# A change to a kernel

A Trainium2 kernel in Tile. Each change is traced through the code before it is run; then its result is given, and at the end why.

## The inputs

From the reference program:

~~~python
D_MODEL = 1024
BATCH = 1
SEQ = 1024
DEPTH = 1
GLA_HEADS = 4
GLA_DK = D_MODEL // (2 * GLA_HEADS)
GLA_DV = D_MODEL // GLA_HEADS
GLA_RANK = 16
GLA_TAU = 16.0
GLA_CHUNK = 64
MLSTM_HEADS = 4
MLSTM_INNER = D_MODEL
MLSTM_DH = MLSTM_INNER // MLSTM_HEADS
MLSTM_CONV = 4
MLSTM_BLOCK = 4
MLSTM_NBLK = MLSTM_INNER // MLSTM_BLOCK
MLSTM_CHUNK = 64
FOX_HEADS = 8
FOX_DH = D_MODEL // FOX_HEADS
FOX_QBLOCK = 128
N_BRANCH = 3
D_FF = ((8 * D_MODEL // 3 + 255) // 256) * 256
FFN_CONV = 3
EPS = 1e-6
IN_SPLITS = (
    GLA_HEADS * GLA_DK, GLA_HEADS * GLA_DK, GLA_HEADS * GLA_DV, GLA_RANK, GLA_HEADS * GLA_DV,
    MLSTM_INNER, MLSTM_INNER,
    FOX_HEADS * FOX_DH, FOX_HEADS * FOX_DH, FOX_HEADS * FOX_DH, FOX_HEADS, FOX_HEADS * FOX_DH,
    N_BRANCH * D_MODEL,
)
N_IN = sum(IN_SPLITS)
kernel_name = 'hybrid_gla_mlstm_fox_convffn'
_first_inputs = setup_inputs
_narrow_inputs = setup_inputs
~~~

The reference program's inputs, by name, type and shape:

~~~text
x: float32 [1, 1024, 1024]
norm_mix: float32 [1, 1024]
w_in: float32 [1, 1024, 12312]
b_gate: float32 [1, 3, 1024]
gla_w_lr: float32 [1, 16, 512]
gla_b_lr: float32 [1, 512]
gla_norm: float32 [1, 1024]
mlstm_conv_w: float32 [1, 4, 1024]
mlstm_conv_b: float32 [1, 1024]
mlstm_wq: float32 [1, 256, 4, 4]
mlstm_wk: float32 [1, 256, 4, 4]
mlstm_wv: float32 [1, 256, 4, 4]
mlstm_w_i: float32 [1, 3072, 4]
mlstm_b_i: float32 [1, 4]
mlstm_w_f: float32 [1, 3072, 4]
mlstm_b_f: float32 [1, 4]
mlstm_skip: float32 [1, 1024]
mlstm_norm: float32 [1, 1024]
fox_b_f: float32 [1, 8]
w_branch: float32 [1, 3, 1024, 1024]
w_out: float32 [1, 1024, 1024]
norm_ffn: float32 [1, 1024]
ffn_w_up: float32 [1, 1024, 5632]
ffn_conv_w: float32 [1, 3, 5632]
ffn_conv_b: float32 [1, 5632]
ffn_w_down: float32 [1, 2816, 1024]
norm_final: float32 [1024]
~~~

## The kernel

This version passes the check below. Parts that the changes do not touch are left out, as marked.

~~~python
from contextlib import ExitStack
import concourse.bass as bass
import concourse.tile as tile
from concourse import mybir
F32 = mybir.dt.float32
F32R = mybir.dt.float32r
BF16 = mybir.dt.bfloat16
I32 = mybir.dt.int32
AF = mybir.ActivationFunctionType
ALU = mybir.AluOpType
PSUM = bass.MemoryType.PSUM
P = 128
T = 1024
D = 1024
KT = 8
NFF = 22
EPS = 1e-6
BIG = 1e30
COLS = {}
_n = 0
for _name, _count in (
    ("nm", 8), ("nf", 8), ("bg", 24), ("blr", 4), ("gn", 8), ("cw", 32), ("cb", 8),
    ("sk", 8), ("mn", 8), ("fw", 132), ("fb", 44), ("gb", 1), ("fxb", 1),
):
    COLS[_name] = _n
# ... lines 26 to 38 stand in the diff
        self.src, self.xc, self.post, self.name, self.nk = (src1, src2), xc, post, name, nk
        self.done, self.wide, self.acc, self.load = done, wide, acc, load
# ... lines 41 to 66 stand in the diff
            yield prev, 3
        yield j, 6
        if prev is not None:
            yield prev, 4
# ... lines 71 to 78 stand in the diff
            yield j, p
class Kern:
    def __init__(self, ctx, tc, a):
        self.ctx, self.tc, self.nc, self.a = ctx, tc, tc.nc, a
        self.written = set()
        self.const = ctx.enter_context(tc.tile_pool(name="const", bufs=1))
        self.dram = ctx.enter_context(tc.tile_pool(name="dram", bufs=1, space=bass.MemoryType.DRAM))
        self.psa = ctx.enter_context(tc.tile_pool(name="psa", bufs=4, space=PSUM))
        self.psg = ctx.enter_context(tc.tile_pool(name="psg", bufs=4, space=PSUM))
        self.big = ctx.enter_context(tc.tile_pool(name="big", bufs=1, reuse_waits="tile"))
        self.swp = ctx.enter_context(tc.tile_pool(name="swp", bufs=1, reuse_waits="tile"))
        self.raw2 = self.sums = None
    def setup(self):
        c, nc, a = self.const, self.nc, self.a
        cst = c.tile([P, 3, P], F32, name="cst")
        nc.sync.dma_start(out=cst, in_=a["consts"][:, 1:4, :])
        self.mposT, self.mneg, self.m01T = (cst[:, i, :] for i in range(3))
# ... lines 96 to 109 left out
        else:
            self.y_d = self.dram.tile([3, KT, P, T], F32, name="y_d")
        self.g_d = self.dram.tile([24, P, T], F32, name="g_d")
        for n, c in (("z_d", 8), ("gq_d", 4), ("gk_d", 4), ("r_d", 8), ("fq_d", 8), ("fk_d", 8), ("fo_d", 8),
                     ("xc_d", 8), ("gv_d", 8), ("fv_d", 8)):
            setattr(self, n, self.dram.tile([c, P, T], F32, name=n))
# ... lines 116 to 118 left out
        self.f_d = self.dram.tile([NFF, P, T], F32, name="f_d")
        self.glr_d = self.dram.tile([16, T], F32, name="glr_d")
        self.nf_d = self.dram.tile([8, T], F32, name="nf_d")
# ... lines 122 to 126 left out
    def group(self, g, dt, name):
        return self.big.tile([P, 4, 2, 512] if dt is F32R else [P, 4, T], dt, tag=f"g{g}", name=name)
# ... lines 129 to 145 left out
    def stream(self, xc):
# ... lines 147 to 156 left out
        yield from gla(0, 0)
        yield from gla(1, 0)
        self.xms = {}
        for h in range(4):
            def dst(m, h=h):
                if 2 * h + m not in self.xms:
                    self.xms[2 * h + m] = self.mp.tile([P, T], F32, tag="xm", name="xm", bufs=3)
# ... lines 164 to 170 left out
        for h in range(4):
            if h > 1:
                yield from gla(h, 0)
            yield from gla(h, 1)
# ... lines 175 to 184 left out
    def norm(self, x, pool, vec):
        nc = self.nc
        junk = pool.tile([P, D], BF16, tag="xs", name="junk", bufs=4)
# ... lines 188 to 199 left out
    def turn4(self, xs, k):
        ps = self.pa()
        for i, x in enumerate(xs):
            self.tr(ps[:, i * P:(i + 1) * P], x[:, k * P:(k + 1) * P])
        return ps
    def blocks0(self, xs, pool, gain):
        nc = self.nc
        b = {}
        for n, k in enumerate((0, 4, 1, 5, 2, 6, 3, 7)):
            ps = self.turn4(xs, k)
# ... lines 210 to 216 left out
    def put(self, xc, n, i, src, base, eng=None):
        if n not in xc:
            xc[n] = {}
            xc["t", n] = self.group(base[n], F32R, f"x{n}")
        t = xc["t", n][:, i, :, :]
        self.split(src, t[:, 0, :], t[:, 1, :], eng)
        xc[n][i] = (t[:, 0, :], t[:, 1, :])
    def blocks1(self, xs, b, pool, gain, xc, base, qtile, ttile):
        nc = self.nc
        t1, b22 = [], []
        for i in range(4):
            ps = self.turn4(xs, i)
            t = ttile(i)
            nc.vector.scalar_tensor_tensor(out=t, in0=ps, scalar=self.col(gain, i), in1=b[i],
                                           op0=ALU.mult, op1=ALU.subtract)
            t1.append(t)
            self.put(xc, 5, i, t, base)
        yield
        for i in range(4):
            ps = self.turn4(xs, 4 + i)
            q = qtile(i)
            nc.scalar.activation(q, ps, AF.Copy, scale=self.col(gain, 4 + i))
            b22.append(q)
            nc.vector.tensor_tensor(out=t1[i], in0=q, in1=t1[i], op=ALU.subtract)
# ... lines 241 to 251 stand in the diff
            self.put(xc, 4, i, b[4 + i], base)
        yield
    def start(self, pool, xc, stream):
        xs = []
        def load(tt):
            x = pool.tile([P, D], F32, tag="x", name="x", bufs=4)
            self.nc.sync.dma_start(out=x, in_=self.a["x"][tt * P:(tt + 1) * P, :])
            return x
        xs = [load(0)]
        self.ident = self.const.tile([P, P], F32, name="ident")
        self.nc.sync.dma_start(out=self.ident, in_=self.a["consts"][:, 0, :])
        xs += [load(tt) for tt in range(1, 4)]
        self.setup()
        xs = [self.norm(x, pool, i % 2) for i, x in enumerate(xs)]
        b = self.blocks0(xs, pool, "nm")
        xs = [load(tt) for tt in range(4, 8)]
# ... lines 268 to 282 stand in the diff
        wm = pool.tile([P, 8, 40], F32, name="wm")
        nc.sync.dma_start(out=wm, in_=self.a["w_misc"])
        wh = pool.tile([P, 8, 40], F32R, name="wmh")
        wl = pool.tile([P, 8, 40], F32R, name="wml")
        self.split(wm, wh, wl)
        glr = pool.tile([16, T], F32, name="glr")
        z = pool.tile([8, T], F32, name="fxz")
        e = pool.tile([8, T], F32, name="fxe")
        for hf in range(2):
            sl = slice(512 * hf, 512 * hf + 512)
            parts = [(n, 4 * kh) for n, kh in (((1, 0), (2, 1)), ((1, 0), (5, 0), (3, 1)))[hf]]
            ps = self.pa()
            for m, (n, k0) in enumerate(parts):
                for i in range(4):
                    xh, xl = xc[n][i]
                    k = k0 + i
                    first, last = m == 0 and i == 0, m == len(parts) - 1 and i == 3
                    self.mm(ps[0:40, :], wh[:, k, :], xh, first, False)
                    self.mm(ps[0:40, :], wh[:, k, :], xl, False, False)
                    self.mm(ps[0:40, :], wl[:, k, :], xh, False, last)
# ... lines 303 to 307 left out
        nc.vector.tensor_tensor_scan(e, self.ones[0:8, 0:1].broadcast_to([8, T]), z, 0.0,
# ... lines 309 to 317 left out
    def mx_post(self, mp, gx, pre):
# ... lines 319 to 337 left out
        for h in range(4):
# ... lines 339 to 345 left out
            for jj in range(2):
                j = 2 * h + jj
                while ("mx", j) not in self.written:
                    yield
                xm = self.xms.pop(j)
# ... lines 351 to 353 left out
                acc = mp.tile([P, T], F32, tag="acc", name="acc", bufs=2)
                nc.vector.tensor_scalar(acc, xm, self.col("cw", 24 + j), self.col("cb", j),
                                        op0=ALU.mult, op1=ALU.add)
                for tap in range(3):
                    s = 3 - tap
                    nc.vector.scalar_tensor_tensor(
                        out=acc[:, s:], in0=xm[:, :T - s], scalar=self.col("cw", 8 * tap + j),
# ... lines 361 to 376 left out
                for hf in (1, 0):
# ... lines 378 to 387 left out
                    halves.append((ah, al))
                nc.sync.dma_start(out=self.xc_d[j], in_=acc)
                yield
                for hf, (ah, al) in zip((1, 0), halves):
                    for w in range(2):
                        ps = self.pa()
                        for n, (b, x) in enumerate(((bh, ah), (bh, al), (bl, ah))):
# ... lines 395 to 404 left out
                    for n, (w, x) in enumerate(((uh, ah), (uh, al), (ul, ah))):
# ... lines 406 to 408 left out
    def mgate(self, mp, gx, pre, rcols, decb, mw_d):
# ... lines 410 to 468 left out
        for i, x in enumerate((am, em, wa)):
# ... lines 470 to 475 left out
    def mlstm(self, pool, rcols, decb, mw_d):
        nc, a = self.nc, self.a
        N = 32
        qks, vas, mbs, qss, Pms, kws, nums = ({} for _ in range(7))
        state = [None]
        def split2(src, name, bufs, eng=None):
            hi = pool.tile(list(src.shape), F32R, tag=f"{name}h", name=f"{name}h", bufs=bufs)
            lo = pool.tile(list(src.shape), F32R, tag=f"{name}l", name=f"{name}l", bufs=bufs)
# ... lines 484 to 506 left out
        def local(g):
            h, c = divmod(g, 8)
            qk = qks.pop(g)
# ... lines 510 to 523 left out
            nc.vector.scalar_tensor_tensor(out=Pm, in0=ps[:, 0:P], scalar=1.0 / 16.0, in1=mbs.pop(g)[:, 0, :],
                                           op0=ALU.mult, op1=ALU.mult)
            Pms[g] = split2(Pm, "Pm", 2)
        def carry(g):
            h, c = divmod(g, 8)
            vh, vl = vas.pop(g)
            Ph, Pl = Pms.pop(g)
            pi = self.pa()
            terms = []
            if c:
                C, Ch, Cl = state[0]
                qh, ql = qss.pop(g)
# ... lines 536 to 538 left out
            for n, (w, x) in enumerate(terms):
                self.mm(pi[:, 0:258], w, x, n == 0, n == len(terms) - 1)
            if c < 7:
                kh, kl = kws.pop(g)
# ... lines 543 to 559 left out
        def finish(hh):
            h, hf = divmod(hh, 2)
            num = nums.pop(hh)
# ... lines 563 to 599 left out
        for s in range(N + 2):
# ... lines 601 to 607 left out
            if 0 <= s - 2 < N:
                carry(s - 2)
                if (s - 2) % 4 == 3:
                    side.append(finish((s - 2) // 4))
# ... lines 612 to 615 left out
        while side:
            self.tick(side)
            yield
    def tick(self, side):
        for g in list(side):
            if next(g, self) is self:
# ... lines 622 to 624 left out
    def gla(self, pool):
# ... lines 626 to 631 left out
        halves, vs, os_, kms, qxs, kss, kts, ats = ({} for _ in range(8))
        S = pool.tile([P, 256], F32, name="S")
        state = [None]
        def split2(src, name, bufs, eng=None):
            hi = pool.tile(list(src.shape), F32R, tag=f"{name}h", name=f"{name}h", bufs=bufs)
            lo = pool.tile(list(src.shape), F32R, tag=f"{name}l", name=f"{name}l", bufs=bufs)
# ... lines 638 to 675 left out
        def values(hh):
            h, q = divmod(hh, 2)
            vs[hh] = [[pool.tile([P, 2, 256], F32R, tag=f"v{w}", name=f"v{w}", bufs=3) for w in "hl"] for _ in range(2)]
            for i in range(2):
# ... lines 680 to 688 left out
                for n, (vh, vl) in enumerate(vs[hh]):
                    self.split(ps[:, 2 * n:2 * n + 2, :], vh[:, :, sl], vl[:, :, sl])
        def prep(g):
            qi, ki, dec, _ = halves[g // 4]
            c = g % 4
            t0 = slice(c * P, c * P + 64)
            t1 = slice(c * P + 64, (c + 1) * P)
            kms[g] = km = pool.tile([P, P], F32, tag="km", name="km", bufs=2)
            nc.gpsimd.tensor_scalar(km[:, 0:64], ki[:, t0], dec[:, c, 0:1], None, op0=ALU.mult)
            nc.gpsimd.tensor_copy(out=km[:, 64:128], in_=ki[:, t1])
            if g % 8:
                qx = pool.tile([P, P], F32, tag="qx", name="qx", bufs=2)
                nc.gpsimd.tensor_copy(out=qx[:, 0:64], in_=qi[:, t0])
                nc.gpsimd.tensor_scalar(qx[:, 64:128], qi[:, t1], dec[:, c, 0:1], None, op0=ALU.mult)
# ... lines 703 to 706 left out
        def local(g):
            qi, ki, dec, _ = halves[g // 4]
# ... lines 709 to 711 left out
            self.mm(ps[:, 64:128], kms.pop(g), qi[:, c * P + 64:(c + 1) * P], True, True)
            nc.vector.copy_predicated(out=att[g % 2], mask=m01, data=ps[:, 0:128])
            ats[g] = split2(att[g % 2], "att", 2, nc.gpsimd)
            if g % 8 < 7:
                pt = self.pa()[:, 0:P]
                self.tr(pt, kss.pop(g))
                kts[g] = split2(pt, "kt", 2)
        def carry(g):
# ... lines 720 to 723 left out
            ah, al = ats.pop(g)
            terms = [(ah, vh), (ah, vl), (al, vh)]
            if c:
                qh, ql = qxs.pop(g)
                Sh, Sl = state[0]
                terms += [(qh, Sh), (ql, Sh), (qh, Sl)]
            for n, (w, x) in enumerate(terms):
                self.mm(po, w, x, n == 0, n == len(terms) - 1)
            if c < 7:
                pu = self.pa()[:, 0:256]
                kh, kl = kts.pop(g)
                for n, (w, x) in enumerate(((kh, vh), (kh, vl), (kl, vh))):
                    self.mm(pu, w, x, n == 0, n == 2)
                if c == 0:
                    nc.vector.tensor_copy(out=S, in_=pu)
                else:
                    nc.vector.scalar_tensor_tensor(out=S, in0=S, scalar=d12[:, c % 4:c % 4 + 1], in1=pu,
                                                   op0=ALU.mult, op1=ALU.add)
                state[0] = split2(S, "S", 1)
            o = pool.tile([P, 256], F32, tag="o", name="o", bufs=6)
            os_.setdefault(g // 4, []).append(o)
            nc.scalar.copy(out=o, in_=po)
        def finish(hh):
            h, hf = divmod(hh, 2)
            o = os_.pop(hh)
# ... lines 749 to 771 left out
        for _ in prologue(0):
            self.tick(side)
            yield
        while side:
            self.tick(side)
            yield
        for s in range(N + 2):
            if s < N:
                while s // 4 not in halves:
# ... lines 781 to 787 left out
            if 0 <= s - 2 < N:
                g = s - 2
                carry(g)
                if g % 4 == 3:
                    side.append(finish(g // 4))
                if g % 4 == 0 and g // 4 < 7:
                    side.append(values(g // 4 + 1))
            if s % 4 == PRO and s // 4 < 7:
                side.append(prologue(s // 4 + 1))
            self.tick(side)
            yield
        while side:
            self.tick(side)
            yield
    def fox(self, pool):
        nc = self.nc
        sc = float(128 ** -0.5)
        heads, vals, qs_, ogs, Ls, pts, pvs = ({} for _ in range(7))
        def load_k(h):
            self.need(("fk", h))
            nf = pool.tile([P, T], F32, tag="nf", name="nf")
            nc.sync.dma_start(out=nf, in_=self.nf_d[h, :].partition_broadcast(P))
            kh = pool.tile([P, T], F32R, tag="kh", name="kh")
            kl = pool.tile([P, T], F32R, tag="kl", name="kl")
# ... lines 812 to 816 left out
            heads[h] = (nf, kh, kl)
        def load_v(h):
            self.need(("fv", h))
            xs = []
            for q in range(2):
                x = pool.tile([P, 512], F32, tag="fin", name="fv", bufs=1)
                nc.sync.dma_start(out=x, in_=self.fv_d[h][:, 512 * q:512 * q + 512])
                xs.append(x)
# ... lines 825 to 827 left out
            for q, x in enumerate(xs):
# ... lines 829 to 835 left out
        def load_q(u):
# ... lines 837 to 842 left out
            nc.scalar.activation(qh, x, AF.Copy, scale=sc)
            nc.vector.scalar_tensor_tensor(out=ql, in0=x, scalar=sc, in1=qh.bitcast(F32),
                                           op0=ALU.mult, op1=ALU.subtract)
            qs_[u] = (qh, ql)
        def probs(u, g):
            h, p = u
            tb = 2 * p + g
            nf, kh, kl = heads[h]
# ... lines 851 to 855 left out
            nc.gpsimd.tensor_tensor(out=nfm, in0=nf[:, ts_], in1=self.mneg, op=ALU.add)
# ... lines 857 to 859 left out
            last = -3.0e38
            ns = 0
            for s0 in range(0, n, 512):
# ... lines 863 to 870 left out
                if e0 > s0:
                    parts.append((slice(s0, e0), nf[:, s0:e0]))
                if s0 <= tb * P < s1:
                    parts.append((ts_, nfm))
                for dst, add in parts:
                    nc.vector.tensor_tensor_reduce(
                        out=L[:, dst], in0=pl[:, dst.start - s0:dst.stop - s0], in1=add, scale=1.0,
                        scalar=last, op0=ALU.add, op1=ALU.max, accum_out=sm[:, ns:ns + 1])
                    last = sm[:, ns:ns + 1]
                    ns += 1
            w = (tb + 1) * P
            nc.vector.tensor_scalar(sm[:, 4:5], last, -1.0, None, op0=ALU.mult)
# ... lines 883 to 904 left out
        def mix(u, c):
            h, p = u
            vh, vl = vals[h]
            hi, lo = pts.pop((u, c))
# ... lines 909 to 929 left out
        side.append(load_v(0))
# ... lines 931 to 936 left out
        for n, u in enumerate(units):
# ... lines 938 to 940 left out
            steps = max(p + 2, 3)
            for i in range(steps):
                if p == 3 and h < 7:
                    if i == 0:
                        load_k(h + 1)
                    if i == 3:
                        side.append(load_v(h + 1))
                if i <= p:
                    turn(u, i)
                j = i - (steps - p - 1)
                if 0 <= j <= p:
                    mix(u, j)
# ... lines 953 to 958 left out
    def combos(self, n, block, xc, base, order, ytile, ttile, engs):
# ... lines 960 to 966 left out
        for p in order:
            for i in range(n):
# ... lines 969 to 978 left out
                    engs[p].tensor_tensor(out=src, in0=src, in1=b, op=ALU.subtract)
                elif p == 6:
                    b = load(1, i, 1)
                    src = ts[i]
                    engs[p].tensor_tensor(out=src, in0=b, in1=src, op=ALU.subtract)
                elif p == 7:
                    src = load(0, i, 0)
                    engs[p].tensor_tensor(out=src, in0=ts[i], in1=src, op=ALU.subtract)
                else:
                    src = load(1, i, 0)
                    engs[p].tensor_tensor(out=src, in0=src, in1=ts[i], op=ALU.subtract)
                due.append((p, i, src))
                if len(due) > LAG:
                    q, m, t = due.pop(0)
                    self.put(xc, q, m, t, base)
                yield
# ... lines 995 to 1001 stand in the diff
            pool, mg = env["late"], env["mg"]
            j = 2 * p + m
            sl = slice(512 * (1 - hf), 512 * (1 - hf) + 512)
            th = pool.tile([P, 512], F32, tag="gth", name="gth", bufs=2)
            nc.sync.dma_start(out=th, in_=self.g_d[8 * b + j][:, sl])
            if y is not None:
                t = x if (m, hf) == (1, 1) else y
                nc.vector.tensor_tensor(out=t, in0=x, in1=y, op=ALU.add)
                x = t
            o = mg[j // 4][:, j % 4, sl]
            nc.vector.scalar_tensor_tensor(out=th if n else o, in0=th, scalar=1.0, in1=x, op0=ALU.add, op1=ALU.mult)
            if n:
                nc.gpsimd.tensor_tensor(out=o, in0=o, in1=th, op=ALU.add)
        def kept(nm):
            return env["late"].tile([P, 512], F32, tag="s5", name=nm, bufs=4) if nm == "s5" else None
        return Job(a["w_br"][8 * b + 2 * p], a["w_br"][8 * b + 2 * p + 1], xc, post, "br", wide=True, kept=kept)
    def out_job(self, env, p, xc, rows, done):
        nc = self.nc
        def load(job):
            mg = env["mg"]
            for i in range(2):
                rows[2 * p + i] = r = self.raw_tile(job, "x2")
                nc.sync.dma_start(out=r, in_=self.a["x"][(2 * p + i) * P:(2 * p + i + 1) * P, :])
            return [mg[kh][:, :, (2 * p + i) * P:(2 * p + i + 1) * P] for i in range(2) for kh in range(2)]
        def acc(m, hf, b):
            o = rows[2 * p + m][:, 512 * hf:512 * hf + 512]
            nc.vector.scalar_tensor_tensor(out=o, in0=b, scalar=0.5, in1=o, op0=ALU.mult, op1=ALU.add)
        return Job(None, None, xc, None, "wo", wide=True, acc=acc, load=load, done=lambda: done(p))
    def wsplit(self, a, nm):
        hi = self.swp.tile([P, 512], F32R, tag="sh", name=f"{nm}h", bufs=4)
        lo = self.swp.tile([P, 512], F32R, tag="sl", name=f"{nm}l", bufs=4)
        self.split(a, self.like(hi, a), self.like(lo, a))
        return hi, lo
    def like(self, t, a):
# ... lines 1036 to 1044 stand in the diff
            self.mm(bank, wh[:, ks], xh, start and k == 0, False, True)
            self.mm(bank, wh[:, ks], xl, False, False, True)
            self.mm(bank, wl[:, ks], xh, False, k == n - 1, True)
    def raw_tile(self, job, name):
        if job.second:
            return self.raw2.tile([P, T], F32, tag="raw2", name=name, bufs=4)
        return self.swp.tile([P, T], F32, tag="raw", name=name, bufs=4)
    def load_w(self, job):
        if job.load is not None:
            job.raw = job.load(job)
            return
        H = P * job.nk
        raw = []
        for src in job.src:
            r = self.raw_tile(job, f"{job.name}_raw")
            self.nc.sync.dma_start(out=r[:, 0:2 * H] if len(src.shape) == 2 else
                                   r[:, 0:2 * H].rearrange("p (j t) -> p j t", t=P), in_=src)
            raw.append(r)
        job.raw = [raw[i][:, H * k:H * k + H] for i in range(2) for k in range(2)]
    def prep(self, job, p):
        a11, a12, a21, a22 = job.raw
# ... lines 1066 to 1072 stand in the diff
            self.nc.gpsimd.tensor_tensor(out=t, in0=a, in1=b, op=op)
            return t
        place = job.sum1 if job.inplace and p != 5 else None
        if p == 1:
            src = a11
        elif p == 2:
            src = a12
        elif p == 4:
            src = a22
        elif p == 5:
            src = job.sum1 = comb(None, a21, a22, ALU.add, "sum1")
        elif p == 6:
            src = job.sum2 = comb(place, job.sum1, a11, ALU.subtract, "sum2")
        elif p == 7:
            src = comb(place, a11, a21, ALU.subtract, "sum3")
        else:
            src = comb(place, a12, job.sum2, ALU.subtract, "sum4")
        job.w[p] = self.wsplit(src, f"w{p}")
    def compute(self, job, p):
        nc, post, acc = self.nc, job.post, job.acc
        x = job.xc[p]
        def bank():
            return self.pa() if job.wide else self.pg()
        def keep(b, nm):
            t = job.kept(nm) if job.kept is not None else None
            if t is None:
                t = self.swp.tile([P, 512], F32, tag="sc", name=nm, bufs=4)
            nc.scalar.copy(out=t, in_=b)
            return t
        if p == 1:
            job.x = self.pg()
        elif p == 5:
            job.z = bank()
        elif p == 2:
# ... lines 1107 to 1113 stand in the diff
            elif p == 6 or p == 3:
                acc(0, 1, b)
            elif p == 5 or p == 7:
                acc(1, 1, b)
            elif p == 4:
                acc(1, 0, b)
        elif p == 1:
            job.s1 = keep(b, "s1")
        elif p == 5:
            job.s5 = keep(b, "s5")
        elif p == 6:
            job.u2 = keep(b, "u2")
        elif p == 2:
            post(0, 0, job.s1, b)
        elif p == 3:
            post(0, 1, job.u2, b)
        elif p == 7:
# ... lines 1131 to 1133 left out
        if p == 4 and job.done is not None:
            job.done()
        for f in job.after.get(p, ()):
            f()
    def gemms(self, seq):
        due = []
        while True:
            while len(due) <= AHEAD:
                nxt = next(seq, None)
                if nxt is None:
                    break
                job, p = nxt
                if job.raw is None:
                    self.load_w(job)
                self.prep(job, p)
                due.append(nxt)
            if not due:
                return
            self.compute(*due.pop(0))
            yield
    def to_tiles(self, outs):
        nc = self.nc
        def post(m, hf, x, y):
            dst = outs(m)[:, 512 * hf:512 * hf + 512]
            if y is None:
# ... lines 1159 to 1162 left out
    def to_dram(self, kinds):
        nc, st = self.nc, self.stp
        def post(m, hf, x, y):
# ... lines 1166 to 1169 left out
            if y is not None:
                nc.vector.tensor_tensor(out=t, in0=x, in1=y, op=ALU.add)
                src = t
            if kind == "raw":
                if y is None:
                    nc.scalar.copy(out=t, in_=x)
            elif kind == "tanh":
                if arg is None:
# ... lines 1178 to 1180 left out
            elif kind == "silu":
                th = t if y is None else x if (m, hf) == (1, 1) else y
# ... lines 1183 to 1186 left out
    def row_norm(self, pool, x, tt):
# ... lines 1188 to 1190 left out
        nc.sync.dma_start(out=self.x2_d[tt], in_=x)
# ... lines 1192 to 1194 left out
    def ffn_jobs(self, xc, tiles, bg):
        nc, a = self.nc, self.a
        def act(j, pool, ua, ug):
            cs = []
            for u, m in ((ua, j), (ug, NFF + j)):
                c = pool().tile([P, T], F32, tag="c", name="c", bufs=3)
                nc.scalar.activation(c, u, AF.Identity, scale=self.col("fw", 88 + m), bias=self.col("fb", m))
                yield
                for tap in range(2):
                    s = 2 - tap
                    nc.vector.scalar_tensor_tensor(out=c[:, s:], in0=u[:, :T - s], scalar=self.col("fw", 44 * tap + m),
                                                   in1=c[:, s:], op0=ALU.mult, op1=ALU.add)
                    yield
                cs.append(c)
            ca, cg = cs
            th = pool().tile([P, T], F32, tag="fth", name="fth", bufs=1)
# ... lines 1211 to 1217 left out
        for j in range(NFF):
# ... lines 1219 to 1223 left out
            def done(j=j, us=us):
                bg.append(act(j, lambda: tiles.pool, us[0], us[1]))
            yield Job(a["w_up"][j], a["w_up"][NFF + j], xc, self.to_tiles(dst), "up", done=done, wide=True)
    def down_job(self, p, k0, nk, acc, wait, xc):
        nc = self.nc
        def add(m, hf, b):
            def run():
                o = acc[2 * p + m][:, 512 * hf:512 * hf + 512]
                nc.vector.tensor_tensor(out=o, in0=o, in1=b, op=ALU.add)
            if 2 * p + m in acc:
                run()
            else:
                assert hf == 0 and m == 0
                wait.append(run)
        src = [self.f_d[k0:k0 + nk, :, (2 * p + m) * P:(2 * p + m + 1) * P].rearrange("j p t -> p j t")
               for m in range(2)]
        return Job(src[0], src[1], xc, None, "dn", nk=nk // 2, wide=True, acc=add)
    def finish(self, pool, x, tt, nfin):
        nc = self.nc
        junk = self.swp.tile([P, D], BF16, tag="ws", name="junk", bufs=3)
        sm = pool.tile([P, 3], F32, tag="fsm", name="fsm", bufs=3)
        nc.scalar.activation(junk, x, AF.Square, accum_out=sm[:, 0:1])
        self.rsqrt(sm[:, 2:3], sm[:, 0:1], 1.0 / D, sm[:, 1:2], 1)
        nc.vector.scalar_tensor_tensor(out=x, in0=x, scalar=sm[:, 2:3], in1=nfin, op0=ALU.mult, op1=ALU.mult)
# ... lines 1248 to 1265 stand in the diff
        stage = ctx.enter_context(ExitStack())
        right = ctx.enter_context(ExitStack())
        left = ctx.enter_context(ExitStack())
        cmb = ctx.enter_context(ExitStack())
        order = (1, 0, 2)
        xc = {}
        env = {}
        rows = {}
        V, G = nc.vector, nc.gpsimd
        def ytile():
            return env["cmb"].tile([P, 512], F32, tag="yb", name="yb", bufs=4)
        def ttile(i):
            return env["cmb"].tile([P, 512], F32, tag=f"T{i}", name="T")
        def wide(jobs):
            for p, j in enumerate(jobs):
                j.second, j.inplace = p > 1, True
            return jobs
        def branch_blocks(b):
            return lambda kh, i, hf: k.y_d[b, 4 * kh + i][:, 512 * (1 - hf):512 * (1 - hf) + 512]
        def dn_blocks(k0, nk):
            return lambda kh, i, hf: a["w_dn"][k0 + kh * (nk // 2) + i][:, 512 * hf:512 * hf + 512]
# ... lines 1287 to 1289 left out
        def sequence():
            ins = list(k.stream(xc))
            gemm = []
            for n, b in enumerate(order):
                x = {}
                jobs = wide([k.merge_job(env, n, b, p, x) for p in range(4)])
                gemm.append((jobs, list(rounds(jobs)), x, branch_blocks(b), {5: V, 6: V, 7: V, 4: V} if n else {5: G, 6: G, 7: G, 4: G}))
            x = {}
            jobs = wide([k.out_job(env, p, x, rows, ready.append) for p in range(4)])
            seq = [(jobs[i], p) for h in ((0, 1), (2, 3)) for p in (1, 2) for i in h]
            seq += list(rounds(jobs, (5, 6)))
            seq += list(rounds(jobs[0:2], (3, 7, 4))) + list(rounds(jobs[2:4], (3, 7, 4)))
            gemm.append((jobs, seq, x, out_blocks, {5: G, 6: G, 7: G, 4: G}))
            bases, m = [], 0
            for _ in gemm:
                bases.append({p: ROLL_BR[(m + i) % 5] for i, p in enumerate(ROUND)})
                m += 7
            def pieces():
# ... lines 1308 to 1323 stand in the diff
                if job is not None:
                    yield job, p
        with ExitStack() as top:
            k.stp = stage.enter_context(pool("stp", side="right"))
            stream = k.gemms(live(sequence()))
            with pool("start") as sp:
                k.start(sp, xc, stream)
            rws = top.enter_context(ExitStack())
            rp = rws.enter_context(pool("mrow"))
            rcols = rp.tile([P, 3, 32], F32, name="rcols")
            decb = rp.tile([P, 32], F32, name="decb")
            mw_d = k.dram.tile([8, 4, 2, P], F32, name="mw_d")
            gx = rp.tile([P, 8, 8], F32, name="gx")
            mxs = top.enter_context(ExitStack())
            k.mp = mxs.enter_context(pool("mx"))
            def mixers():
                pg = k.pa()
                yield from k.mx_post(k.mp, gx, pg)
                mxs.close()
                with pool("mg") as mp:
                    yield from k.mgate(mp, gx, pg, rcols, decb, mw_d)
                    yield from k.misc(mp, xc)
                with pool("mh") as hp:
                    yield from k.mlstm(hp, rcols, decb, mw_d)
                rws.close()
                with pool("gla") as gp:
                    yield from k.gla(gp)
# ... lines 1351 to 1363 stand in the diff
            next(stream)
        stage.close()
        late = ctx.enter_context(ExitStack())
        env["late"] = late.enter_context(pool("late", side="right"))
        env["mg"] = [k.group(g, F32, f"mg{g}") for g in (5, 6)]
        for _ in range(3 * 28):
            next(stream)
        late.close()
        lp = right.enter_context(pool("lead", side="right"))
        xc = {}
        bg = []
        class Tiles:
            pool = None
            def __call__(self, j, m):
                if m == 0 and j < LEADS:
                    return lp.tile([P, T], F32, name=f"ua{j}")
                return self.pool.tile([P, T], F32, tag="u", name="u", bufs=4)
        tiles = Tiles()
        chunks, k0 = [], 0
        for nk in DN_CHUNKS:
            chunks.append((k0, nk))
            k0 += nk
        acc, wait, dn = {}, [], {}
        def acc_row(p, i):
            acc[i] = p.tile([P, D], F32, name=f"acc{i}")
            nc.sync.dma_start(out=acc[i], in_=k.x2_d[i])
        def ffn():
            jobs = list(k.ffn_jobs(xc, tiles, bg))
            seqs, parts = [], []
            for c, (k0, nk) in enumerate(chunks):
                last = c == len(chunks) - 1
                x = {}
                ds = [k.down_job(p, k0, nk, acc, wait, x) for p in range(4)]
                ps = ORDER if last else ROUND
# ... lines 1398 to 1404 stand in the diff
                        j.second = p % 2 == 1
                        j.done = lambda p=p: dn["done"].extend((2 * p, 2 * p + 1))
                    seqs.append((ds, list(products(ds))))
                else:
                    wide(ds)
                    seqs.append((ds, list(rounds(ds))))
            def pieces():
# ... lines 1412 to 1428 stand in the diff
        cmb.close()
        with pool("oh", side="right") as hp:
            while len(ready) < 2:
                next(stream)
            for tt in range(4):
                k.row_norm(hp, rows[tt], tt)
            next(stream)
            b = k.blocks0([rows[tt] for tt in range(4)], hp, "nf")
            next(stream)
            for p in (1, 2):
                for i in range(4):
                    k.put(xc, p, i, b[i + 4 * (p - 1)], MAP_FF)
            for _ in stream:
                pass
            for tt in range(4, 8):
# ... lines 1444 to 1453 stand in the diff
            for g in list(bg):
                if next(g, bg) is bg:
                    bg.remove(g)
                    counts[0] += 1
        counts = [0]
        with pool("ffn") as fp:
            tiles.pool = fp
            while counts[0] < NFF:
                if counts[0] == LEADS and lp is not None:
# ... lines 1463 to 1478 stand in the diff
            nc.sync.dma_start(out=nfin, in_=a["norm_final"].partition_broadcast(P))
            for _ in stream:
                if dn["done"]:
                    i = dn["done"].pop(0)
                    k.finish(ep, acc[i], i, nfin)
            for i in dn["done"]:
                k.finish(ep, acc[i], i, nfin)
class Lazy:
    def __init__(self, make):
        self.make, self.gen = make, None
    def __next__(self):
        if self.gen is None:
            self.gen = self.make()
        return next(self.gen)
def layout(inputs):
    import numpy as np
    g = {n: np.asarray(v) for n, v in inputs.items()}
# ... lines 1496 to 1500 left out
    def fm(c0):
        units.append(kmajor(win[:, c0:c0 + P], 8))
# ... lines 1503 to 1528 left out
    def put(name, v, i=0):
        v = v.reshape(-1, P)
        cols[:, COLS[name] + i:COLS[name] + i + v.shape[0]] = v.T
    put("nm", g["norm_mix"][0])
    put("nf", g["norm_ffn"][0])
    put("bg", g["b_gate"][0].reshape(-1))
    put("blr", g["gla_b_lr"][0])
    put("gn", g["gla_norm"][0])
    for t in range(4):
        put("cw", g["mlstm_conv_w"][0, t], 8 * t)
    put("cb", g["mlstm_conv_b"][0])
    put("sk", g["mlstm_skip"][0])
    put("mn", g["mlstm_norm"][0])
    for t in range(3):
        put("fw", g["ffn_conv_w"][0, t], 44 * t)
    put("fb", g["ffn_conv_b"][0])
# ... lines 1545 to 1550 left out
    up = np.tril(np.ones((P, P), bool), -1)
    consts[:, 0, :] = np.eye(P, dtype=f)
    consts[:, 1, :][up] = BIG
    consts[:, 2, :][up.T] = -BIG
# ... lines 1555 to 1572 left out
def kernel(**inputs):
    import numpy as np
    import concourse.bacc as bacc
    from concourse.bass_utils import run_bass_kernel_spmd
# ... lines 1577 to 1582 left out
    args["out"] = nc.dram_tensor("out_0", (T, D), F32, kind="ExternalOutput").ap()
# ... lines 1584 to 1586 left out
    return r.results[0]["out_0"].reshape(1, T, D)
~~~

## The check

Each version is built for the chip and then run in the instruction-level simulator with its race detector on. The run must end, and the outputs must be finite and agree with the reference within bounds. A version can fail by a data race, a semaphore race, a deadlock, NaN or inf, wrong values, a read of memory that it has not written, or a refusal by the build. The simulator fills memory that was never written with NaN and refuses most reads of bytes that still belong to an earlier tile. Tile gives a tile its slot at its first write; tiles of one tag take their slots in the order in which the code first writes them, while other ready work may be reordered; a deadlock over slots is found when the kernel is built. The race detector takes semaphore waits and drains, with what follows from them, as order. Queue order serves between TensorE's matmuls and transposes, except in the row-tile case below; on another engine it does not order a compute instruction's write after an earlier compute instruction's read, whatever the distance. It also counts as data races, when nothing orders them, two engines on one PSUM bank and 32-partition quadrant, reads included; two matmuls from different row tiles of one tiling mode into one bank and quadrant; and two Pool instructions in which different Q7 cores both read or both write the same 16 partitions, the cores being counted from each operand's start partition. A wait on an engine's compute instruction covers its earlier compute instructions. Most reads of SBUF or PSUM bytes last written under another tensor's name are refused, padding included.

## Change 1, to the kernel above

~~~diff
--- before.py
+++ after.py
@@ -26,13 +26,13 @@
     _n += _count
 NCOLS = _n
 U_MX, U_MZ, U_GLA, U_FOX, U_GATE = 0, 8, 16, 40, 72
-MAP_IN = {1: 0, 5: 1, 6: 2, 2: 3, 7: 4, 3: 5, 4: 6}
-MAP_FF = {1: 3, 2: 4, 5: 0, 6: 1, 7: 2, 3: 5, 4: 6}
+MAP_IN = {1: 0, 2: 1, 5: 2, 6: 3, 3: 4, 7: 5, 4: 6}
+MAP_FF = {1: 3, 2: 4, 5: 0, 6: 1, 3: 2, 7: 5, 4: 6}
 ORDER = (1, 5, 6, 2, 7, 3, 4)
 ROUND = (1, 2, 5, 6, 3, 7, 4)
 LAG = 1
 ROLL_BR = (0, 1, 2, 3, 4)
-ROLL_DN = (3, 0, 1, 4, 2, 5, 6)
+ROLL_DN = (3, 4, 0, 1, 2, 5, 6)
 DN_CHUNKS = (8, 8, 6)
 class Job:
     def __init__(self, src1, src2, xc, post, name, nk=4, done=None, wide=False, acc=None, load=None, kept=None):
@@ -41,26 +41,10 @@
         self.kept = kept
         self.raw, self.w, self.after = None, {}, {}
         self.second, self.held, self.inplace, self.sum1 = False, None, False, None
-def products(jobs, lead=0):
+def products(jobs, lead=0, tail=0):
+    yield from rounds(jobs[:lead])
     prev = None
-    head = []
-    for n, j in enumerate(jobs):
-        if n < lead:
-            head.append(j)
-            yield j, 1
-            yield j, 2
-            if n < lead - 1:
-                continue
-            for i, h in enumerate(head):
-                yield h, 5
-                if i:
-                    yield head[i - 1], 3
-                yield h, 6
-                if i:
-                    yield head[i - 1], 4
-                yield h, 7
-            prev = j
-            continue
+    for j in jobs[lead:len(jobs) - tail]:
         yield j, 1
         yield j, 5
         if prev is not None:
@@ -71,8 +55,16 @@
         yield j, 2
         yield j, 7
         prev = j
+    if not tail:
+        yield prev, 3
+        yield prev, 4
+        return
+    last = list(rounds(jobs[len(jobs) - tail:]))
+    yield last[0]
     yield prev, 3
+    yield last[1]
     yield prev, 4
+    yield from last[2:]
 def rounds(jobs, ps=ROUND):
     for p in ps:
         for j in jobs:
@@ -241,11 +233,11 @@
             self.put(xc, 6, i, t1[i], base)
         yield
         for i in range(4):
+            self.put(xc, 3, i, b22[i], base)
+        yield
+        for i in range(4):
             nc.gpsimd.tensor_tensor(out=b[i], in0=t1[i], in1=b[i], op=ALU.subtract)
             self.put(xc, 7, i, b[i], base)
-        yield
-        for i in range(4):
-            self.put(xc, 3, i, b22[i], base)
         yield
         for i in range(4):
             nc.gpsimd.tensor_tensor(out=b[4 + i], in0=b[4 + i], in1=t1[i], op=ALU.subtract)
@@ -268,15 +260,16 @@
         for i in range(4):
             self.put(xc, 1, i, b[i], MAP_IN)
         next(stream)
+        next(stream)
         xs = [self.norm(x, pool, i % 2) for i, x in enumerate(xs)]
         for i in range(4):
             self.put(xc, 2, i, b[4 + i], MAP_IN, self.nc.gpsimd if i < 2 else None)
-        for _ in range(3):
+        for _ in range(2):
             next(stream)
-        for n, _ in enumerate(self.blocks1(xs, b, pool, "nm", xc, MAP_IN,
+        for _ in self.blocks1(xs, b, pool, "nm", xc, MAP_IN,
                                            lambda i: pool.tile([P, 512], F32, tag=f"q{i}", name=f"b22_{i}"),
-                                           lambda i: pool.tile([P, 512], F32, tag="xs", name="t1", bufs=4))):
-            for _ in range(1 if n < 2 else 2):
+                                           lambda i: pool.tile([P, 512], F32, tag="xs", name="t1", bufs=4)):
+            for _ in range(2):
                 next(stream)
     def misc(self, pool, xc):
         nc = self.nc
@@ -995,7 +988,6 @@
         while due:
             q, m, t = due.pop(0)
             self.put(xc, q, m, t, base)
-            yield
     def merge_job(self, env, n, b, p, xc):
         nc, a = self.nc, self.a
         def post(m, hf, x, y):
@@ -1036,9 +1028,9 @@
         if len(a.shape) == 2:
             return t[:, 0:a.shape[1]]
         return t[:, 0:a.shape[1] * a.shape[2]].rearrange("p (j t) -> p j t", t=a.shape[2])
-    def prod(self, bank, w, x, start):
+    def prod(self, bank, w, x, start, nk):
         wh, wl = w
-        n = len(x)
+        n = nk
         for k in range(n):
             ks = slice(k * P, (k + 1) * P)
             xh, xl = x[k]
@@ -1066,7 +1058,7 @@
         def comb(t, a, b, op, nm):
             if t is None:
                 if job.held is not None:
-                    t = job.held.tile([P, 512], F32, tag="S", name=nm, bufs=4)
+                    t = job.held(nm)
                 else:
                     t = self.swp.tile([P, 512], F32, tag="ws", name=nm, bufs=3)
                 t = self.like(t, a11)
@@ -1107,7 +1099,7 @@
             job.y = bank()
         b = {1: "x", 6: "x", 7: "x", 4: "x", 5: "z", 3: "z", 2: "y"}[p]
         b = getattr(job, b)
-        self.prod(b, job.w.pop(p), x, p in (1, 5, 2))
+        self.prod(b, job.w.pop(p), x, p in (1, 5, 2), job.nk)
         if acc is not None:
             if p == 1 or p == 2:
                 acc(0, 0, b)
@@ -1248,18 +1240,16 @@
         nc.sync.dma_start(out=self.a["out"][tt * P:(tt + 1) * P, :], in_=x)
 LEADS = 2
 PRO = 1
-RATE = 10
+RATE = 4
 MLX = 3
 NX = 110
 AHEAD = 2
+TAIL = 2
 def body(tc, stop=None, **a):
     def pool(name, side=None, **kw):
         return tc.tile_pool(name=name, bufs=1, side=side, reuse_waits="tile", **kw)
     def after(job, p, f):
         job.after.setdefault(p, []).append(f)
-    def steps(gen, n):
-        for _ in range(n):
-            next(gen, None)
     with ExitStack() as ctx:
         k = Kern(ctx, tc, a)
         nc = k.nc
@@ -1308,16 +1298,23 @@
                 for (jobs, seq, x, blocks, engs), base in zip(gemm, bases):
                     yield from k.combos(4, blocks, x, base, ROUND, ytile, ttile, engs)
             gen = pieces()
-            for p in ORDER:
-                after(ins[-1], p, lambda: steps(gen, 2))
-            for g in gemm:
+            made = [0]
+            def more(free):
+                for _ in range(2 if "cmb" in env else 0):
+                    if made[0] < 4 * free + LAG and next(gen, gen) is not gen:
+                        made[0] += 1
+            for n, (job, p) in enumerate(rounds(ins[-TAIL:])):
+                after(job, p, lambda n=n: more(min(5, (n + 1) // TAIL)))
+            for m, g in enumerate(gemm):
                 for n, (job, p) in enumerate(g[1]):
-                    after(job, p, lambda c=2 if g is gemm[0] and n < 6 else 1: steps(gen, c))
-            yield from products(ins, LEADS)
+                    left = [q for _, q in g[1][n + 1:]]
+                    whole = [q in left for q in ROUND + (left[0] if left else 0,)].index(bool(left))
+                    after(job, p, lambda f=5 + 7 * m + (whole if left else 7): more(f))
+            yield from products(ins, LEADS, TAIL)
             yield None, 0
             for jobs, seq, x, blocks, engs in gemm:
                 for j in jobs:
-                    j.held = env["wide"]
+                    j.held = lambda nm: env["wide"].tile([P, 512], F32, tag="S", name=nm, bufs=4)
                 yield from seq
         def live(seq):
             for job, p in seq:
@@ -1351,13 +1348,12 @@
                 with pool("fox") as fp:
                     yield from k.fox(fp)
             mix = mixers()
-            for n in range(12, 12 + 7 * 45):
+            n = 14
+            while next(mix, mix) is not mix:
+                if n >= NX and n % RATE == RATE - 1:
+                    next(mix, None)
                 next(stream)
-                next(mix, None)
-                if n >= NX and n % RATE == RATE - 1 or n >= 300:
-                    next(mix, None)
-            for _ in mix:
-                pass
+                n += 1
         env["wide"] = k.raw2 = left.enter_context(pool("wide"))
         env["cmb"] = cmb.enter_context(pool("cmb"))
         while ("g", 23) not in k.written:
@@ -1398,7 +1394,7 @@
                 base = {p: ROLL_DN[i] for i, p in enumerate(ps)}
                 parts.append(k.combos(nk // 2, dn_blocks(k0, nk), x, base, ps,
                                       lambda: k.swp.tile([P, 512], F32, tag="ws", name="yb", bufs=3),
-                                      lambda i: k.swp.tile([P, 512], F32, tag="sc", name="T", bufs=4),
+                                      lambda i: dn["right"].tile([P, 512], F32, tag=f"T{i}", name="T"),
                                       {5: G, 6: G, 7: G, 4: G}))
                 if last:
                     for p, j in enumerate(ds):
@@ -1412,17 +1408,23 @@
                 for g in parts:
                     yield from g
             gen = pieces()
-            for p in ORDER:
-                after(jobs[-1], p, lambda: steps(gen, 2))
-            for n, (ds, seq) in enumerate(seqs):
-                for m, (job, p) in enumerate(seq):
-                    after(job, p, lambda c=2 if n == 0 and m < 14 else 1: steps(gen, c))
-            yield from products(jobs, LEADS)
+            made = [0]
+            per = [nk // 2 for _, nk in chunks for _ in range(7)]
+            def more(free):
+                for _ in range(2):
+                    if made[0] < sum(per[:free]) + LAG and next(gen, gen) is not gen:
+                        made[0] += 1
+            for n, (job, p) in enumerate(rounds(jobs[-TAIL:])):
+                after(job, p, lambda n=n: more((n + 1) // TAIL))
+            for n, (job, p) in enumerate(q for ds, seq in seqs[:-1] for q in seq):
+                after(job, p, lambda n=n: more(7 + (n + 1) // 4))
+            for job, p in seqs[-1][1]:
+                after(job, p, lambda: more(99))
+            yield from products(jobs, LEADS, TAIL)
             for ds, seq in seqs:
-                for job, p in seq:
-                    if p not in (1, 2):
-                        job.held = dn["pool"]
-                    yield job, p
+                for j in ds:
+                    j.held = lambda nm: k.swp.tile([P, 512], F32, tag="sc", name=nm, bufs=4)
+                yield from seq
         ff = k.gemms(ffn())
         for _ in range(12):
             next(stream)
@@ -1444,10 +1446,11 @@
                 k.row_norm(hp, rows[tt], tt)
             for _ in range(2 * LEADS):
                 next(ff)
-            for _ in k.blocks1([rows[tt] for tt in range(4, 8)], b, hp, "nf", xc, MAP_FF,
-                               lambda i: k.swp.tile([P, 512], F32, tag="sc", name="b22", bufs=4),
-                               lambda i: env["wide"].tile([P, 512], F32, tag="S", name="t1", bufs=4)):
-                pass
+            for n, _ in enumerate(k.blocks1([rows[tt] for tt in range(4, 8)], b, hp, "nf", xc, MAP_FF,
+                               lambda i: hp.tile([P, 512], F32, tag=f"q{i}", name="b22"),
+                               lambda i: env["wide"].tile([P, 512], F32, tag="S", name="t1", bufs=4))):
+                for _ in range(LEADS if n < 3 else 0):
+                    next(ff)
         left.close()
         stream = ff
         def background():
@@ -1463,16 +1466,15 @@
                     right.close()
                     lp = None
                     k.raw2 = right.enter_context(pool("dnr", side="right"))
-                    for i in (0, 2, 4):
-                        acc_row(k.raw2, i)
+                    dn["right"] = k.raw2
+                    acc_row(k.raw2, 0)
                 next(stream)
                 for _ in range(4 if counts[0] + len(bg) == NFF else 1):
                     background()
         with pool("dn2") as ep:
-            dn["pool"] = ep
             dn["done"] = []
             nfin = ep.tile([P, D], F32, name="nfin")
-            for i in (6, 1, 3, 5, 7):
+            for i in (2, 4, 6, 1, 3, 5, 7):
                 acc_row(ep, i)
             for f in wait:
                 f()
~~~

### Trace

1. Hunks in order.
- `MAP_IN`, `MAP_FF`, `ROLL_DN`: which `g0..g6` slot (`big`, one buffer each) holds each operand.
- `products`: leads become `rounds`, and the tail becomes `rounds` interleaved with `prev`.
- `blocks1`: operand 3 before 7. `start`: 14 stream steps instead of 12.
- `combos`: last yield gone. `prod`: length from `job.nk`. `held`: now a callable.
- `body`: `more(free)` gates `combos`, and the mixer loop is rewritten.
- FFN: `T{i}` moves from `sc` to `dnr`; down sums move to `sc`; accumulators 2 and 4 move to `dn2`; `b22` moves to `hp`; `ff` steps run inside `blocks1`.

2. Start. `next(stream)` twice computes product 1 of both leads after `put(xc, 1, ...)`, and two more compute product 2. `blocks1` yields five times (5, 6, 3, 7, 4), each followed by two steps. That is 2+2+10 = 14, matching `n = 14`, and every `x[k]` exists at its compute. The `self.mp` tiles belong to later jobs: `gla(0,0)` and `gla(1,0)` come first, and `dst` runs only in `post`.

3. PSUM under paired rounds. Input jobs put x, y and z in `psg`, four buffers. Leads: x twice, y released by its post, then z twice: four live. Tail: 1a is emitted while `prev` holds x and z (three live), `prev` 3 ends z, 1b makes three, `prev` 4 ends x. Then 5a and 5b reach four. For up jobs z is in `psa`: two live, leaving two for `turn4`. This fits.

4. `sc`, four buffers. `s1` ends at product 2, so the pair holds s5, s5, u2, u2: four. In the tail, `prev` s5 plus s1a and s1b is three. This fits too.

5. `raw`, four buffers. Does the tail ask for six? Order is 1a, prev 3, 1b, prev 4. Loading b's two tiles finds prev's second tile still to be read by `src = a22`. b's first tile takes the slot freed by prev 3. b's second tile waits for the split of prev 4. That split needs neither b's second tile nor anything after it, since 1b's split reads only `a11` of b's first tile. Other ready work may be reordered, so no cycle follows.

6. `combos` counting. With `LAG = 1`, step s has done s-1 puts. Step 29 drains put 28 and goes on into the next generator, so the rule holds across pieces once the yield is gone. `made[0] < 4 * free + LAG` stops at 4·free+1 steps, hence 4·free puts: exactly the groups released.

7. Input tail to first merge. Groups free as 1→g0, 2→g1, 5→g2, 6→g3, 3→g4, and `ROLL_BR` takes 0,1,2,3,4. `made` after tail computes 0 to 11 is 1,3,5,7,9,11,13,15,17,19,21,21. Five groups are ready before the first merge. Later global group j uses slot j mod 5, allowed when `whole` has passed group j-5. g5 and g6 go to `mg` after the input products end.

8. Last piece against `cmb.close()`. For m=3, free is 26+whole; the cap is 105 until product 1 is complete. In the output order, product 1 ends at compute 5 and product 2 at compute 7. `made` goes 107, 109, 111, then 112 and exhaustion at compute 8. Twelve steps precede the close, so no tile is asked of a closed pool.

9. Mixer loop. 96 units are 48 jobs, 336 computes; 14 are spent, so 322 remain. The new loop gives the mixers about 322+56 = 378 advances before inputs run out; the old one gave about 361, then drained the remainder. The mixers' length and `need` stand in left-out lines, so it cannot be settled. A slightly late end is softened by `"cmb" in env`.

10. FFN inputs. Output groups 21..27 lie in slots 1,2,3,4,0,1,2 for 1,2,5,6,3,7,4. FFN 1→g3 and 2→g4 follow output products 5 and 6. The others come after `for _ in stream: pass`, and g5, g6 replace `mg`, whose reads are emitted by then.

11. Could a lead reach `self.pool` while it is `None`? `post` touches m=1 only at products 7 and 4. Steps inside `blocks1` run for n<3: products 5, 6 and 3. Operand 3 now comes third, so all operands exist and only m=0 tiles in `lp` are written.

12. FFN `more`. The tail frees seven groups in `ROUND` order, and `ROLL_DN` gives 3,4,0,1,2,5,6, the same slots in order. `made` after tail computes is 1,3,5,7,9,...,27, capped at 29. Middle chunk: free is 7+(n+1)//4, one group per four products. Last chunk: 3 per group via `per`; its first group, g3, opens at free 15, after chunk 1's product 1. The caps match.

13. `ws`, three buffers, shared by tail sums and `yb`. Before compute 4, prep 6a wants `sum2` while sum1a, sum1b and the lagged `yb` 7 live. That `yb` goes to g4, already freed by compute 3, and its put depends on nothing later. At made=5, sum1a, `yb` and sum1b are three. At made=17 the put waits for compute 9, whose weight was prepared earlier. No loop closes.

14. Down sums in `sc`: four jobs in place keep four `sum1`. The last chunk is not in place; sum2_prev, sum3_prev, sum1_j, sum4_prev are four. `T{i}` no longer competes there, and `dn["right"]` is set at `counts[0] == LEADS`, long before the tail.

15. Deferred `add`: rows 2, 4 and 6 may now be missing until `dn2` opens. Products 1 and 2 give only (0,0), so the assertion holds. The last two acts drain at four yields per step, so on the printed yields few down products precede `for f in wait`, before product 6 adds to the x bank.

16. Space. `dnr`: 16+4+8 = 28 KiB, before 16+12 = 28. `dn2`: nfin plus seven rows, 32 KiB, before 24+8 = 32. `hp` grows by 8 KiB after `cmb` (16 KiB) has closed; its total cannot be formed.

17. The riskiest new access is the lagged `yb` in `ws` beside paired sums; it closes through `made[0] < sum(per[:free]) + LAG`, with its releasing product already prepared. The mixers' length and `hp` stay open, but no printed line leads to a failure. The forecast is a pass.

Verdict before the run: it passes the check (chance of passing: 80 in 100).

### Result

The version passed the check.

## Why change 1 passed

A near version deadlocked:

~~~text
DeadlockException: Deadlock detected!
Tile dn_raw_22669 (needed by I-22670, InstDMACopy from kernel.py::1052) is waiting for a slot of tag 'raw2' of pool 'dnr' (bufs=4); all of that tag's slots are held by dn_raw_21973, dn_raw_21975, dn_raw_22015, dn_raw_22017.
Tile dn_raw_21897 (needed by I-21898, InstDMACopy from kernel.py::1052) is waiting for a slot of tag 'raw' of pool 'swp' (bufs=4); all of that tag's slots are held by up_raw_21439, up_raw_21441, up_raw_21486, up_raw_21488.
Tile T_21710 (needed by I-21711, InstDMACopy from kernel.py::971) is waiting for a slot of tag 'sc' of pool 'swp' (bufs=4); all of that tag's slots are held by T_21672, T_21702, s5_21664, s5_21698.
[cut]
~~~

From that version to this one (the hunks that bear on the fault; 2 others are left out):

~~~diff
--- before.py
+++ after.py
@@ -1395,5 +1395,5 @@
                 parts.append(k.combos(nk // 2, dn_blocks(k0, nk), x, base, ps,
                                       lambda: k.swp.tile([P, 512], F32, tag="ws", name="yb", bufs=3),
-                                      lambda i: k.swp.tile([P, 512], F32, tag="sc", name="T", bufs=4),
+                                      lambda i: dn["right"].tile([P, 512], F32, tag=f"T{i}", name="T"),
                                       {5: G, 6: G, 7: G, 4: G}))
                 if last:
@@ -1423,8 +1423,7 @@
             yield from products(jobs, LEADS, TAIL)
             for ds, seq in seqs:
-                for job, p in seq:
-                    if p not in (1, 2):
-                        job.held = dn["pool"]
-                    yield job, p
+                for j in ds:
+                    j.held = lambda nm: k.swp.tile([P, 512], F32, tag="sc", name=nm, bufs=4)
+                yield from seq
         ff = k.gemms(ffn())
         for _ in range(12):
@@ -1468,14 +1467,13 @@
                     lp = None
                     k.raw2 = right.enter_context(pool("dnr", side="right"))
-                    for i in (0, 2, 4):
-                        acc_row(k.raw2, i)
+                    dn["right"] = k.raw2
+                    acc_row(k.raw2, 0)
                 next(stream)
                 for _ in range(4 if counts[0] + len(bg) == NFF else 1):
                     background()
         with pool("dn2") as ep:
-            dn["pool"] = ep
             dn["done"] = []
             nfin = ep.tile([P, D], F32, name="nfin")
-            for i in (6, 1, 3, 5, 7):
+            for i in (2, 4, 6, 1, 3, 5, 7):
                 acc_row(ep, i)
             for f in wait:
~~~

The easiest break is in the tail pair of up jobs, whose evacuations fill all four `sc` buffers: s5, s5, u2, u2. `more` makes combination tiles at the same time. `made` is 9 after 5a and 11 after 5b. Steps 1 to 8 belong to products 1 and 2 (four each), so step 9 makes T0 and steps 10 and 11 make T1 and T2.

In the near version the T tiles were in `sc`. Its message shows exactly that: two s5 and two T hold the tag, and `T_21710`, likely T2, waits. The T tiles stay live through the later sums. The s5 tiles are likely freed only at product 7 (its post is left out). Before that, product 6 needs `sc` slots for u2, and they queue behind T. The waits for `raw` and `raw2` are likely downstream.

The passing version has `dn["right"].tile([P, 512], F32, tag=f"T{i}", name="T")`: one `dnr` slot per T, opened at `counts[0] == LEADS`. The down sums move to `sc`, where they are made after the up jobs' s5 and u2 tiles. Only row 0 stays in `dnr`: raw 16, T 8 and row 4 KiB give 28, as 16+12 did.

The deciding rule, slots given in order of first write, comes from the check's text; the message names the full tag.

On a chip. No chip run of this version is shown, and a pass in the simulator leaves that open.

The trace in hindsight. The forecast was right. Step 14 decided it with "`T{i}` no longer competes there", but without tracing the cycle; step 17 ranked `ws` riskier.

Step 4: "`prev` s5 plus s1a and s1b is three". `prev` still holds u2, which product 3 reads before 1b; at most two are live, if product 7 reads s5 (left out).
Step 9: "about 322+56 = 378 advances". The extras are n = 111 to 335 by four: 57, giving 379.
Step 14: "sum2_prev, sum3_prev, sum1_j, sum4_prev are four". sum3_prev is split before 1_j; three are live.

Step 15 guessed "few" products; the bound is eight, since product 5 calls `acc(1, 1, b)` and the assertion would fire. The pass settles that, step 9's mixer length and step 16's `hp` space.

To carry over. When producer steps are moved to run during the tail of earlier jobs, list by step number which long-lived tiles they first write, and add them to the tiles that those jobs still need in the same tag.
